# A change to a kernel

A Trainium2 kernel in raw Bass. Each change is traced through the code before it is run; then its result is given, and at the end why.

## The inputs

From the reference program:

~~~python
D_MODEL = 1024
BATCH = 1
SEQ = 1024
DEPTH = 1
DEC_BATCH = 1
DEC_SEQ = 512
PAST_LEN = 128
MIX_WIDTH = D_MODEL
HEAD_DIM = 64
D_FOURIER = MIX_WIDTH // 2
D_LRU = MIX_WIDTH - D_FOURIER
N_FOURIER_HEADS = D_FOURIER // HEAD_DIM
N_LRU_HEADS = D_LRU // HEAD_DIM
D_IN = D_FOURIER + 2 * D_LRU
CONV_WIDTH = 4
CONV_PAD_LEFT = 2
CONV_PAD_RIGHT = CONV_WIDTH - 1 - CONV_PAD_LEFT
LRU_C = 8.0
D_FF = 4 * D_MODEL
N_MOD = 6
EPS = 1e-6
kernel_name = "hybrid_fnet_rglru_adaln_encoder"
_drawn_inputs = setup_inputs
def setup_inputs(seed: int = 0) -> dict:
    key = jax.random.key(seed)
    ks = jax.random.split(key, 24)
    f32 = jnp.float32
    nrm = lambda k, shape, scale: (jax.random.normal(k, shape, f32) * scale).astype(f32)
    a0 = jax.random.uniform(ks[18], (DEPTH, 2, D_LRU), f32, 0.9, 0.999)
    return {
        "x_prompt": nrm(ks[0], (BATCH, SEQ, D_MODEL), 1.0),
        "x_sample": nrm(ks[1], (DEC_BATCH, DEC_SEQ, D_MODEL), 1.0),
        "c_prompt": nrm(ks[2], (BATCH, D_MODEL), 1.0),
        "c_sample": nrm(ks[3], (DEC_BATCH, D_MODEL), 1.0),
        "g_mix": 1.0 + nrm(ks[4], (DEPTH, D_MODEL), 0.02),
        "g_mlp": 1.0 + nrm(ks[5], (DEPTH, D_MODEL), 0.02),
        "w_mod": nrm(ks[6], (DEPTH, D_MODEL, N_MOD * D_MODEL), 0.5 * D_MODEL ** -0.5),
        "b_mod": nrm(ks[7], (DEPTH, N_MOD * D_MODEL), 0.02),
        "w_in": nrm(ks[8], (DEPTH, D_MODEL, D_IN), D_MODEL ** -0.5),
        "w_fourier": nrm(ks[9], (DEPTH, N_FOURIER_HEADS, HEAD_DIM, HEAD_DIM), HEAD_DIM ** -0.5),
        "conv_w": nrm(ks[10], (DEPTH, CONV_WIDTH, D_LRU), 0.5),
        "conv_b": nrm(ks[11], (DEPTH, D_LRU), 0.02),
        "w_rgate": nrm(ks[12], (DEPTH, 2, N_LRU_HEADS, HEAD_DIM, HEAD_DIM), HEAD_DIM ** -0.5),
        "b_rgate": nrm(ks[13], (DEPTH, 2, N_LRU_HEADS, HEAD_DIM), 0.02),
        "w_igate": nrm(ks[14], (DEPTH, 2, N_LRU_HEADS, HEAD_DIM, HEAD_DIM), HEAD_DIM ** -0.5),
        "b_igate": nrm(ks[15], (DEPTH, 2, N_LRU_HEADS, HEAD_DIM), 0.02),
        "lru_lambda": jnp.log(a0) - jnp.log1p(-a0),
        "w_out": nrm(ks[16], (DEPTH, MIX_WIDTH, D_MODEL), MIX_WIDTH ** -0.5),
        "w_ff1": nrm(ks[17], (DEPTH, D_MODEL, D_FF), D_MODEL ** -0.5),
        "w_ff2": nrm(ks[19], (DEPTH, D_FF, D_MODEL), D_FF ** -0.5),
        "g_final": 1.0 + nrm(ks[20], (D_MODEL,), 0.02),
    }
def setup_inputs(seed=0):
    import zlib
    import numpy as np
    out = dict(_drawn_inputs(seed))
    spreads = {}
    factors = {'g_mix': 8.0,
     'g_mlp': 18.057,
     'conv_b': 3.863,
     'b_rgate': 23.038,
     'b_igate': 8.0,
     'g_final': 8.049}
    for name, (base, spread) in spreads.items():
        noise = np.random.default_rng([zlib.crc32(name.encode()), seed]).standard_normal(out[name].shape)
        drawn = base * np.exp(spread * noise) if base else spread * noise
        out[name] = __import__('jax').numpy.asarray(drawn.astype(out[name].dtype))
    for name, factor in factors.items():
        out[name] = (out[name] * factor).astype(out[name].dtype)
    return out
~~~

## The kernel

This version passes the check below. Parts that the changes do not touch are left out, as marked.

~~~python
from contextlib import ExitStack
import numpy as np
import concourse.bass as bass
from concourse import mybir
F32 = mybir.dt.float32
F32R = mybir.dt.float32r
ALU = mybir.AluOpType
ACT = mybir.ActivationFunctionType
AX = mybir.AxisListType
P = 128
CH = 512
SEQS = (1024, 512)
OFFS = (0, 1024)
T = sum(SEQS)
NCH = T // CH
SEQ_OF = (0, 0, 1)
D = 1024
KD = D // P
DF = 512
FT = DF // P
# ... lines 21 to 28 left out
NTILE = 3 * FT
# ... lines 30 to 32 left out
NPAIR = NB // 2
GF = 4
# ... lines 35 to 56 left out
UPADW = UPAD[1] + PADL + SEQS[1] + PADR
# ... lines 58 to 69 left out
def build_encoder(nc, vec_d, xT_d, w_mod_d, w_mod1_d, w_in_d, w_gate_d, w_four_d, w_out_d, w_ff1_d, w_ff2_d,
# ... lines 71 to 76 left out
    def place(name, shape, dtype, offset):
        at[name] = offset
        return nc.alloc_sbuf_tensor_at(name, shape, dtype, offset=offset)
# ... lines 80 to 104 left out
    A0 = cur[0]
    QT = 4 * T
    HALF = FT * QT
    hi_f = place("hi_f", [P, NCH, FT, CH], F32R, A0)
    lo_f = place("lo_f", [P, NCH, FT, CH], F32R, A0 + HALF)
    hi_r = place("hi_r", [P, NCH, FT, CH], F32R, A0 + 2 * HALF)
    lo_r = place("lo_r", [P, NCH, FT, CH], F32R, A0 + 3 * HALF)
    X0 = A0 + 4 * HALF
    W0 = X0 + 2 * HALF
    x = place("x", [P, NCH, KD, CH], F32, X0)
    def hi(c, k):
        return (hi_f, hi_r)[k // FT][:, c, k % FT, :]
    def lo(c, k):
        return (lo_f, lo_r)[k // FT][:, c, k % FT, :]
    rr = place("rr", [P, T], F32, X0)
    ii = place("ii", [P, T], F32, X0 + QT)
    aa = place("aa", [P, T], F32, X0 + 2 * QT)
    qq = place("qq", [P, T], F32, X0 + 3 * QT)
    uc = place("uc", [P, T], F32, X0 + 4 * QT)
    hf = place("hf", [P, T], F32, X0 + 5 * QT)
    uc_hi = place("uc_hi", [P, T], F32R, X0 + 6 * QT)
    uc_lo = place("uc_lo", [P, T], F32R, X0 + 7 * QT)
    yr = place("yr", [P, FT, T], F32, W0)
    u_pad = place("u_pad", [P, UPADW], F32, W0 + HALF)
    s0 = W0 + HALF + (4 * UPADW + 31) // 32 * 32
    mod_raw = place("mod_raw", [P, 2, 2048], F32, s0)
    ab_hi = place("ab_hi", [P, 2, FT, P], F32R, s0)
    ab_lo = place("ab_lo", [P, 2, FT, P], F32R, s0 + 4096)
    a_f32 = place("a_f32", [P, FT, P], F32, s0 + 8192)
    mod_row = place("mod_row", [P, CH], F32, s0 + 16384)
    s1 = s0 + 16384 + 2048
    win_hi = [place(f"win_hi{i}", [P, KD, P], F32R, s1 + 8192 * i) for i in range(2)]
    win_lo = [place(f"win_lo{i}", [P, KD, P], F32R, s1 + 8192 * i + 4096) for i in range(2)]
    s2 = s1 + 16384
# ... lines 139 to 144 left out
    sq8 = place("sq8", [P, KD, CH], F32, W0)
    sq8_other = place("sq8_other", [P, KD, CH], F32, A0 + 16384)
    diag_first = place("diag_first", [P, CH], F32, W0 + 16384)
    rstd_sb = place("rstd_sb", [P, CH], F32, W0 + 18432)
    NQ = 4
    QF = D // NQ
    mod_first = [place(f"mod_first{q}", [P, 2, KD, QF], F32, o)
                 for q, o in enumerate((A0, A0 + 2 * HALF, A0 + 2 * HALF + 16384, s0))]
    wf_raw = place("wf_raw", [P, FT * P], F32, s3 + 4096)
    u_f = [place("u_f0", [P, T], F32, s0 + 10240), place("u_f1", [P, T], F32, W0 + HALF),
           place("u_f2", [P, T], F32, X0 + 6 * QT), place("u_f3", [P, T], F32, X0 + 7 * QT)]
    HT = T // 2
    HOFF = (0, SEQS[0] // 2)
    fold = [place(f"fold{f}", [P, 2, HT], F32, o) for f, o in enumerate((s3, X0 + 3 * QT, s3, s0 + 10240))]
    fold_at = (X0 + 4 * QT, A0 + 32768)
    fold_hi = [place(f"fold_hi{i}", [P, 2, HT], F32R, o) for i, o in enumerate(fold_at)]
    fold_lo = [place(f"fold_lo{i}", [P, 2, HT], F32R, o + QT) for i, o in enumerate(fold_at)]
# ... lines 162 to 174 stand in the diff
    wo_raw = [place(f"wo_raw{i}", [P, FT * P], F32, s3 + 2048 * i) for i in range(3)]
    tmp = [place(f"tmp{i}", [P, CH], F32, s3 + 2048 * i) for i in range(3)]
    assert s2 >= W0 + 65536
    n_acc = place("n_acc", [P, CH], F32, s2 + 2048)
    n_sq = tmp[:2]
    n_t = [place("n_t", [P, CH], F32, s2), tmp[2]]
    h2_f = place("h2_f", [P, NCH, FT, CH], F32, A0)
    h2_r = place("h2_r", [P, NCH, FT, CH], F32, A0 + 2 * HALF)
    lo2_f = place("lo2_f", [P, NCH, FT, CH], F32R, A0)
    hi2_f = place("hi2_f", [P, NCH, FT, CH], F32R, A0 + HALF)
    lo2_r = place("lo2_r", [P, NCH, FT, CH], F32R, A0 + 2 * HALF)
    hi2_r = place("hi2_r", [P, NCH, FT, CH], F32R, A0 + 3 * HALF)
    t1_at, t2_at, t12_at, t4_at = X0, X0 + 32768, X0 + 16384, W0 + 24576
    t1_s, t1_lo, t1_hi = (place(n, [P, FT, CH], dt, t1_at + o) for n, dt, o in (
        ("t1_s", F32, 0), ("t1_lo", F32R, 0), ("t1_hi", F32R, 8192)))
# ... lines 190 to 211 left out
    w1_raw = [place(f"w1_raw{b}", [P, FT * P], F32, W0 + 2048 * b) for b in range(4)]
    w1_hi = [place(f"w1_hi{i}", [P, FT * P], F32R, W0 + 8192 + 4096 * i) for i in range(4)]
    w1_lo = [place(f"w1_lo{i}", [P, FT * P], F32R, W0 + 10240 + 4096 * i) for i in range(4)]
    w1_s = [place(f"w1_s{i}", [P, FT * P], F32, W0 + 10240 + 4096 * i) for i in range(4)]
    w1_s2 = place("w1_s2", [P, FT * P], F32, W0 + 49152)
    hid_at = W0 + 51200
    hid = [place(f"hid{j}", [P, HTOK], F32, hid_at + 3072 * o) for j, o in enumerate((0, 5, 1, 6, 3, 4, 2))]
    assert t4_at + 24576 <= W0 + 49152 and hid_at + 7 * 3072 <= nc.sbuf_usable_end
    w2_raw = [place(f"w2_raw{i}", [P, GF, CH], F32, A0 + o) for i, o in enumerate((
        0, 16384, 40960, 65536, 8192, 122880))]
    w2_hi = [place(f"w2_hi{i}", [P, GF, CH], F32R, A0 + o) for i, o in enumerate((24576, 32768))]
    w2_lo = [place(f"w2_lo{i}", [P, GF, CH], F32R, A0 + o) for i, o in enumerate((49152, 57344))]
    hin_at = (A0 + 98304, A0 + 73728, A0 + 110592)
    hin = [place(f"hin{i}", [P, GF, HTOK], F32, o) for i, o in enumerate(hin_at)]
    hin_lo = [place(f"hin_lo{i}", [P, GF, HTOK], F32R, o) for i, o in enumerate(hin_at)]
    hin_hi = [place(f"hin_hi{i}", [P, GF, HTOK], F32R, o) for i, o in enumerate((
        A0 + 131072, A0 + 86016, hid_at))]
    x2 = place("x2", [P, KD, T], F32, W0)
# ... lines 230 to 276 left out
    in_mm = sem("in_mm")
# ... lines 278 to 287 left out
    fold_done = sem("fold_done")
# ... lines 289 to 292 left out
    pq_hi_done, pq_lo_done = sem("pq_hi_done"), sem("pq_lo_done")
# ... lines 294 to 298 left out
    tab_hi_done, tab_lo_done = sem("tab_hi_done"), sem("tab_lo_done")
    mixr_hi, mixr_lo = sem("mixr_hi"), sem("mixr_lo")
    mixf_hi, mixf_lo = sem("mixf_hi"), sem("mixf_lo")
    wo_hi_done, wo_lo_done = sem("wo_hi_done"), sem("wo_lo_done")
# ... lines 303 to 344 left out
    def norm_diag(n):
        return diag_first if n < NN else n_acc
    def chunk_of(n):
        return n if n < NN else ORDER[n - NN]
    def first_load(n):
        j, g = divmod(n, GF)
        return GF * sum(len(W2_PARTS[i]) for i in range(j)) + (g * len(W2_PARTS[j]) if g else 0)
    def sums_before(n):
        j, g = divmod(n, GF)
        return GF * sum(W2_ADDS[:j]) + (g * W2_ADDS[j] if g else 0)
    def loaded(m):
        return 16 * (m // RAWS + 1)
    def gates_after(j, c):
        f, r = divmod(NCH * j + c - (2 * NCH - 1), 2 * NCH)
        return (2 * f + r // 2, r % 2) if 0 <= f < FT and r < 4 else None
# ... lines 360 to 366 stand in the diff
    AB_AFTER = 2 * FT + 1
    block = ctx.enter_context(nc.Block())
    @block.sync
    def _(sp):
        sp.dma_start(vec[:], vec_d).then_inc(ld_vec, 16)
        for c in range(NCH):
            sp.dma_start(x[:, c, :, :], xT_d[:, c * CH:(c + 1) * CH].rearrange("(k p) n -> p k n", p=P)
                         ).then_inc(ld_x[c], 16)
        sp.dma_start(win_raw[:], w_in_d[TILES[0]]).then_inc(ld_win, 16)
        sp.dma_start(dft_head[:], dft_head_d).then_inc(ld_dft, 16)
        for q in range(NQ):
            sp.dma_start(mod_first[q][:].rearrange("p i k n -> p (i k n)"), w_mod1_d[q]).then_inc(ld_first[q], 16)
        def load_mod(s):
            r, k = divmod(s, KD)
            sp.wait_ge(mod_mm, mod_count(max(s - 2, KD - 1)))
# ... lines 382 to 384 left out
        for j in range(NTILE):
            if j + 1 < NTILE:
                sp.wait_ge(win_lo_done, j + 1)
                sp.dma_start(win_raw[:], w_in_d[TILES[j + 1]]).then_inc(ld_win, 16)
            for s in mod_steps_after(j):
                load_mod(s)
            if j % 2 == 1 and j // 2 + 1 < FT:
                f = j // 2 + 1
                sp.wait_ge(wg_lo_done, f)
                sp.dma_start(wg_raw[:], w_gate_d[f]).then_inc(ld_wg, 16)
            if j == 2 * FT - 1:
                sp.wait_ge(wg_lo_done, FT)
                sp.dma_start(wf_raw[:], w_four_d).then_inc(ld_wf, 16)
        sp.wait_ge(lru_done, FT)
        sp.dma_start(tab_raw[:], dft_seq_d).then_inc(ld_tab, 16)
        def load_wo(i):
            if i < 3:
                sp.wait_ge(fold_lo_done, 3)
            else:
                sp.wait_ge(wo_lo_done, i - 2)
            half, d = divmod(WO_ORDER[i], KD)
            k0 = FT * (1 - half)
            sp.dma_start(wo_raw[i % 3][:], w_out_d[d, :, k0 * P:(k0 + FT) * P]).then_inc(ld_wo[i % 3], 16)
        for i in range(16):
            load_wo(i)
        sp.wait_ge(mixf_hi, FT * NCH)
        sp.wait_ge(mixf_lo, FT * NCH)
        for c in range(NCH):
            sp.dma_start(x[:, c, :, :], xT_d[:, c * CH:(c + 1) * CH].rearrange("(k p) n -> p k n", p=P)
                         ).then_inc(ld_x[c], 16)
        def spill(i):
            c = ORDER[i]
            sp.wait_ge(out_evac, (i + 1) * KD)
            sp.dma_start(x_mid[:, c], x[:, c]).then_inc(st_x[c], 16)
        def load_w1(q, blocks):
            pair = JOBS[q][0]
            for b in blocks:
                half = b % 2
                src = w_ff1_d[(b // 2) * NPAIR + pair, :, half * FT * P:(half + 1) * FT * P]
# ... lines 424 to 431 left out
        def w2_freed(m):
            n = next(i for i in range(NSTEP) if first_load(i + 1) > m)
            j, g = divmod(n, GF)
# ... lines 435 to 444 left out
        def load_step(n):
            j, g = divmod(n, GF)
            for at, b in enumerate(W2_PARTS[j]):
# ... lines 448 to 452 left out
                if b < SUM1:
                    tiles = slice((b % 2) * NPAIR + GF * g, (b % 2) * NPAIR + GF * (g + 1))
                    src = w_ff2_d[tiles, :, (b // 2) * CH:(b // 2 + 1) * CH].rearrange("t p n -> p t n")
# ... lines 456 to 520 left out
    def _(pe):
# ... lines 522 to 537 left out
        def mod_step(s):
            r, k = divmod(s, KD)
# ... lines 540 to 562 left out
        def first_tile(q):
            pe.wait_ge(win_lo_done, 1)
            for c in range(NCH):
# ... lines 566 to 569 left out
                if q == NQ - 1:
                    m.then_inc(in_mm, 1)
# ... lines 572 to 577 left out
        def in_tile(j, c):
# ... lines 579 to 587 left out
            m.then_inc(in_mm, 1)
        def gates(g, gate):
            f, d = divmod(g, 2)
# ... lines 591 to 619 left out
        for j in range(NTILE):
# ... lines 621 to 636 left out
        BE, BT = 3, 5
        def pq(f):
            if f == 0:
                pe.wait_ge(in_evac, NCH * NTILE)
                pe.wait_ge(ab_set, 1)
            pe.wait_ge(fold_lo_done, f + 1)
            for i, parts in enumerate((((0, 0),), ((1, 0),), ((0, 1), (1, 1)))):
                after(pe, pq_lo_done, 3 * (f - 1) + i + 1)
                for t, s in parts:
                    for n in range(SEQS[s] // 2 // P):
                        cols = slice(HOFF[s] + n * P, HOFF[s] + (n + 1) * P)
                        o = (n + 2 * s * t) * P
                        m = three(bank[i][:, o:o + P], fold_hi[f % 2][:, t, cols], fold_lo[f % 2][:, t, cols],
                                  ab_hi[:, t, f, :], ab_lo[:, t, f, :], True, True)
                m.then_inc(pq_mm, 1)
        def edge_products():
            pe.wait_ge(mod_cols, NQ + 2)
            pe.wait_ge(edge_done, FT)
            for f in range(FT):
                m = pe.matmul(bank[NBK][:, 4 * f:4 * f + 4], a_f32[:, f, :], edge[:, f, :], start=True, stop=True)
            m.then_inc(edge_mm, 1)
        def eo(f):
            b = f % 2
            for t in range(2):
                pe.wait_ge(pq_lo_done, 3 * f + t + 1)
                pe.wait_ge(tab_lo_done, 4 * (t + 1))
                after(pe, eo_done, 3 * (f - 1) + 1)
                for n in range(4):
# ... lines 665 to 685 stand in the diff
                q = half * KD + d
# ... lines 687 to 700 stand in the diff
            out_half(0, d, 1, d, False, True).then_inc(out_mm, 1)
        pe.wait_ge(mixf_lo, FT * NCH)
        for i in range(1, NCH):
            for d in range(KD):
                n = (i - 1) * KD + d
                pe.wait_ge(out_evac, n % 6 + 1 if n < 6 else KD + n - 5)
                out_half(ORDER[i], d, 0, n % 6, True, False)
                out_half(ORDER[i], d, 1, n % 6, False, True).then_inc(out_mm, 1)
                if d == 0:
                    if i == 1:
                        pe.wait_ge(out_evac, KD)
                    norm_sum(NN + i - 1)
                elif d == 1:
                    norm_spread(NN + i - 1)
        def three_more(out, w_hi, w_lo, v_hi, v_lo, first, last):
            pe.matmul(out, w_lo, v_hi, start=first, stop=False, skip_group_check=True)
            pe.matmul(out, w_hi, v_lo, start=False, stop=False, skip_group_check=True)
# ... lines 718 to 769 left out
        def ff2_step(n):
            j, g = divmod(n, GF)
            pe.wait_ge(w2_lo_done, n + 1)
            pe.wait_ge(hin_lo_done, n + 1)
            for u, k in enumerate(BANK_ORDER):
# ... lines 775 to 782 left out
                for i, (dd, o, size) in enumerate(BANKS[k]):
# ... lines 784 to 799 left out
    def _(act):
        def square(n, k):
# ... lines 802 to 810 left out
            else:
                if n == NN and k == 0:
                    act.wait_ge(wo_lo_done, 16)
# ... lines 814 to 824 left out
        def split_win_hi(j):
            act.wait_ge(ld_win, 16 * (j + 1))
            if j >= 2:
                act.wait_ge(in_mm, NCH * (j - 1))
            act.activation(win_hi[j % 2][:].rearrange("p k m -> p (k m)"), win_raw[:], ACT.Copy
                           ).then_inc(win_hi_done, 1)
        def split_wg_hi(f):
            act.wait_ge(ld_wg, 16 * (f + 1))
            after(act, gate_mm, 4 * NCH * f)
            act.activation(wg_hi[:].rearrange("p g m -> p (g m)"), wg_raw[:], ACT.Copy).then_inc(wg_hi_done, 1)
# ... lines 835 to 845 left out
        act.activation(rstd_sb[:], norm_bank(1)[:], ACT.Copy).then_inc(rstd_copied, 1)
        split_win_hi(0)
        def mod_copy(n):
            act.wait_ge(mod_mm, n + 1 if n < NQ else mod_count((n - NQ + 2) * KD - 1))
            after(act, mod_tr, n)
            act.activation(mod_row[:], bank[MB][:], ACT.Copy).then_inc(mod_rows, 1)
# ... lines 852 to 875 left out
        def evac_in(j):
            for c in range(NCH):
                n = NCH * j + c
                act.wait_ge(in_mm, n + 1)
                src = bank[n % 4][:]
                cols = slice(c * CH, (c + 1) * CH)
                if j < 2 * FT and j % 2 == 0:
# ... lines 883 to 885 left out
                    act.activation(u_pad[:, o:o + CH], src, ACT.Copy).then_inc(in_evac, 1)
                elif j < 2 * FT:
                    act.activation(yr[:, j // 2, cols], src, ACT.Gelu_apprx_tanh).then_inc(in_evac, 1)
                else:
# ... lines 890 to 896 left out
                    act.activation(u_f[f][:, cols], src, ACT.Copy).then_inc(in_evac, 1)
                if c == 1 and 0 < j < NTILE - 1:
# ... lines 899 to 911 left out
                elif n >= 2 * NCH and gates_after(*divmod(n - 1, NCH)):
                    lru_sqrt(gates_after(*divmod(n - 1, NCH))[0])
                if (j, c) in ((4, 0), (8, 0)):
                    mod_copy(NQ + j // 4 - 1)
        def gate_sigmoids(g, gate):
            f, d = divmod(g, 2)
# ... lines 918 to 924 left out
        def lru_coefficients(g):
            f, d = divmod(g, 2)
# ... lines 927 to 938 left out
        def fold_split_hi(f):
            act.wait_ge(fold_done, f + 1)
            if f > 1:
                act.wait_ge(pq_mm, 3 * (f - 1))
            elif f == 1:
                act.wait_ge(in_mm, NCH * NTILE)
            else:
                act.wait_ge(lru_done, FT)
            act.activation(fold_hi[f % 2][:].rearrange("p t n -> p (t n)"),
                           fold[f][:].rearrange("p t n -> p (t n)"), ACT.Copy).then_inc(fold_hi_done, 1)
        for j in range(NTILE):
            evac_in(j)
            if j == NTILE - 2:
                fold_split_hi(0)
            if j == AB_AFTER:
                act.wait_ge(ab_mm, 1)
                act.activation(a_f32[:].rearrange("p f m -> p (f m)"), bank[GB[0]][:], ACT.Copy)
                act.activation(ab_hi[:, 0].rearrange("p f m -> p (f m)"), bank[GB[0]][:], ACT.Copy)
                act.activation(ab_hi[:, 1].rearrange("p f m -> p (f m)"), bank[GB[1]][:], ACT.Copy
                               ).then_inc(ab_act, 1)
        def split_wo_hi(i):
# ... lines 960 to 972 stand in the diff
        def pq_split_hi(f):
# ... lines 974 to 984 stand in the diff
        def edge_out():
            act.wait_ge(edge_mm, 1)
            src = bank[NBK][:, 0:4 * FT].rearrange("p (f e) -> p f e", e=4)
            for s in range(2):
                for sign in range(2):
# ... lines 990 to 996 stand in the diff
            m.then_inc(yf_edge, 1)
        def copy_e(f):
            act.wait_ge(bias_done, 1)
            for s in range(2):
                act.wait_ge(eo_mm, 2 * f + s + 1)
                after(act, eo_done, 3 * (f - 1) + 1 + 2 * s)
                src = bank[3][:] if s == 0 else bank[5][:, 0:256]
                h = SEQS[s] // 2
# ... lines 1005 to 1038 stand in the diff
            s = SEQ_OF[c]
            for k in tiles:
                m = n * KD + k
                act.wait_ge(xn_done, xn_count(n) + k + 1)
                act.activation((h2_f, h2_r)[k // FT][:, c, k % FT, :], n_t[k % 2][:], ACT.Identity,
                               bias=mod[:, SHIFT2, k, s:s + 1]).then_inc(hhi_done, 1)
        def token_hi(i, part):
            v, v_hi, _ = token_operand(i, part)
            if i in (P1, P2, P3):
                act.wait_ge(hhi_done, (2 * NN if part else NN + (2 if i == P3 else 1)) * KD)
            else:
                act.wait_ge(op_sum, 4 * part + {P5: 1, P6: 2, P7: 3, P4: 4}[i])
            act.activation(v_hi, v, ACT.Copy).then_inc(op_hi[i], 1)
        def split_w1_hi(q, i):
            o = 7 * q + i
            if o < 4:
# ... lines 1055 to 1064 left out
            act.activation(w1_hi[o % 4][:], src[:], ACT.Copy).then_inc(w1_hi_done, 1)
        def ff1_out(q, i, j, step):
# ... lines 1067 to 1071 left out
            act.activation(hid[j][:, c0:c1], ps[:, buf + c0:buf + c1], ACT.Relu if i == P4 else ACT.Copy
# ... lines 1073 to 1100 left out
        def split_w2_hi(n):
# ... lines 1102 to 1111 left out
            act.activation(w2_hi[n % 2][:], w2_raw[m % RAWS][:], ACT.Copy).then_inc(w2_hi_done, 1)
        def split_hin_hi(n):
# ... lines 1114 to 1121 left out
            act.activation(hin_hi[n % 3][:], hin[n % 3][:], ACT.Copy).then_inc(hin_hi_done, 1)
# ... lines 1123 to 1193 left out
    def _(dve):
# ... lines 1195 to 1199 left out
        def add_square(n, k):
            i = adds_v(n) + add_order(n).index(k)
# ... lines 1202 to 1267 left out
        def mod_quarter_columns(q):
            dve.wait_ge(mod_tr, q + 1)
            tiles = slice(2 * q, 2 * q + 2)
            src = bank[NBK][:, 0:8].rearrange("p (i k s) -> p i k s", i=2, k=2)
            bm = vec[:, V_BMOD:V_BMOD + 2 * KD].rearrange("p (i k) -> p i k", i=2)
            for s in range(2):
                m = dve.tensor_tensor(mod[:, 0:2, tiles, s], src[:, :, :, s], bm[:, :, tiles], ALU.add)
            m.then_inc(mod_cols, 1)
            dve.wait_ge(mod_cols, q + 1)
            for s in range(2):
                m = dve.scalar_tensor_tensor(amp1[:, tiles, s], mod[:, SCALE1, tiles, s], 1.0,
                                             vec[:, V_GMIX + 2 * q:V_GMIX + 2 * q + 2], ALU.add, ALU.mult)
            m.then_inc(amp_set, 1)
        def first_split(q):
            for c in range(NCH):
# ... lines 1283 to 1288 left out
                dve.tensor_tensor(lo(c, k), x[:, c, k, :], hi(c, k), ALU.subtract).then_inc(hlo_done, 1)
# ... lines 1290 to 1315 left out
        def conv_split():
            chain(dve.tensor_copy(uc_hi[:], uc[:]))
            dve.tensor_tensor(uc_lo[:], uc[:], uc_hi[:], ALU.subtract).then_inc(conv_done, 1)
# ... lines 1319 to 1326 left out
        def lru_group(g):
            f, d = divmod(g, 2)
# ... lines 1329 to 1337 left out
            if d == 1:
# ... lines 1339 to 1341 left out
                dve.tensor_tensor(yr[:, f, :], yr[:, f, :], hf[:], ALU.mult).then_inc(lru_done, 1)
# ... lines 1343 to 1362 left out
        for t in range(2):
            m = dve.tensor_tensor(ab_lo[:, t].rearrange("p f m -> p (f m)"), bank[GB[t]][:],
                                  ab_hi[:, t].rearrange("p f m -> p (f m)"), ALU.subtract)
        m.then_inc(ab_set, 1)
        def edges(f):
            dve.wait_ge(in_evac, NCH * (2 * FT + f + 1))
            for s in range(2):
                u = u_f[f][:, OFFS[s]:OFFS[s] + SEQS[s]]
                dve.tensor_copy(edge[:, f, 2 * s:2 * s + 1], u[:, SEQS[s] // 2:SEQS[s] // 2 + 1])
                m = dve.tensor_reduce(alt[:, s, :], u.rearrange("p (n t) -> p t n", t=2), AX.X, ALU.add)
            chain(m)
            for s in range(2):
                m = dve.tensor_tensor(edge[:, f, 2 * s + 1:2 * s + 2], alt[:, s, 0:1], alt[:, s, 1:2], ALU.subtract)
            m.then_inc(edge_done, 1)
            dve.wait_ge(edge_done, f + 1)
        def make_fold(f):
# ... lines 1379 to 1381 left out
            elif f == 2:
                dve.wait_ge(fold_lo_done, 1)
            elif f == 3:
                dve.wait_ge(fold_done, 1)
            for s in range(2):
                h, o, fo = SEQS[s] // 2, OFFS[s], HOFF[s]
                u = u_f[f]
                mirror = u[:, o + 2 * h - 1:o + h:-1]
                dve.tensor_tensor(fold[f][:, 0, fo + 1:fo + h], u[:, o + 1:o + h], mirror, ALU.add)
                dve.tensor_tensor(fold[f][:, 1, fo + 1:fo + h], u[:, o + 1:o + h], mirror, ALU.subtract)
                dve.tensor_copy(fold[f][:, 0, fo:fo + 1], u[:, o:o + 1])
                m = dve.memset(fold[f][:, 1, fo:fo + 1], 0.0)
            m.then_inc(fold_done, 1)
        def fold_split_lo(f):
            dve.wait_ge(fold_hi_done, f + 1)
# ... lines 1397 to 1406 stand in the diff
                dve.wait_ge(pq_hi_done, 3 * f + i + 1)
                dve.scalar_tensor_tensor(pq_lo[b][:, i, :], bank[i][:], SEQS[0 if i < 2 else 1] ** -0.5,
                                         pq_hi[b][:, i, :], ALU.mult, ALU.subtract).then_inc(pq_lo_done, 1)
        def unfold(f):
            for s in range(2):
                h = SEQS[s] // 2
                o = OFFS[s]
                dve.wait_ge(e_done, 4 * f + 2 * s + 2)
                dve.wait_ge(eo_mm, 2 * f + s + 1)
                odd = bank[4][:] if s == 0 else bank[5][:, 256:512]
                m = dve.tensor_tensor(yf[:, f, o:o + h], e_sb[s][:, 0:h], odd[:, 0:h], ALU.subtract)
                if s == 0:
                    m = dve.tensor_tensor(yf[:, f, o + 2 * h - 1:o + h:-1], e_sb[s][:, 1:h], odd[:, 1:h], ALU.add)
                    m.then_inc(eo_done, 1)
                else:
                    m.then_inc(eo_done, 1)
                    dve.tensor_tensor(yf[:, f, o + 2 * h - 1:o + h:-1], e_sb[s][:, 1:h], odd[:, 1:h], ALU.add
                                      ).then_inc(eo_done, 1)
        edges(0)
        make_fold(0)
        edges(1)
        make_fold(1)
# ... lines 1429 to 1454 stand in the diff
                dve.tensor_tensor(lo_f[:, c, f, :], yf[:, f, c * CH:(c + 1) * CH], hi_f[:, c, f, :],
                                  ALU.subtract).then_inc(mixf_lo, 1)
        def norm_apply(n, tiles=range(KD)):
            c = chunk_of(n)
            s = SEQ_OF[c]
            dve.wait_ge(norm_bc, n + 1)
            for k in tiles:
                if k >= 2:
                    dve.wait_ge(hhi_done, n * KD + k - 1)
                dve.scalar_tensor_tensor(n_t[k % 2][:], x[:, c, k, :], amp2[:, k, s:s + 1], norm_bank(n)[:],
                                         ALU.mult, ALU.mult).then_inc(xn_done, 1)
        def token_sum(step, part):
            v = {i: token_operand(i, part)[0] for i in range(7)}
            dve.wait_ge(hhi_done, (2 * NN - 1 + part) * KD)
            after(dve, op_sum, 4 * part + step - 1)
            if step == 1:
                dve.wait_ge(st_x[1 if part else 0], 16)
                m = dve.tensor_tensor(v[P5], v[P7], v[P1], ALU.subtract)
            elif step == 2:
                if part == 0:
                    dve.wait_ge(st_x[2], 16)
                m = dve.tensor_tensor(v[P6], v[P3], v[P5], ALU.subtract)
            elif step == 3:
                m = dve.tensor_tensor(v[P7], v[P3], v[P7], ALU.subtract)
            else:
                dve.wait_ge(out_mm, 3 * KD if part else 2 * KD + 6)
                m = dve.tensor_tensor(v[P4], v[P2], v[P6], ALU.subtract)
            m.then_inc(op_sum, 1)
        def token_lo(i, part):
# ... lines 1484 to 1486 left out
            dve.tensor_tensor(v_lo, v, v_hi, ALU.subtract).then_inc(op_lo[i], 1)
# ... lines 1488 to 1514 left out
        def hid_out(q, step):
# ... lines 1516 to 1540 left out
            elif step == T1:
                dve.wait_ge(hid_step, at + B12)
                after(dve, st_hid[S_T1], 16 * q)
                m = dve.tensor_tensor(slot[S_T1][:, cols], slot[S_T3][:, cols], slot[S_B11][:, cols], ALU.subtract)
            elif step == T3:
                dve.wait_ge(hid_step, at + T1)
                m = dve.tensor_tensor(slot[S_T3][:, cols], slot[S_B22][:, cols], slot[S_T3][:, cols], ALU.subtract)
            elif step == T2:
                after(dve, st_hid[S_T2], 16 * q)
                m = dve.tensor_tensor(slot[S_T2][:, cols], slot[S_B22][:, cols], slot[S_T1][:, cols], ALU.subtract)
            else:
# ... lines 1552 to 1554 left out
                m = dve.tensor_tensor(slot[S_T4][:, cols], slot[S_B21][:, cols], slot[S_T2][:, cols], ALU.subtract)
            m.then_inc(hid_step, 1)
        def w2_add(n):
# ... lines 1558 to 1563 left out
            if j == 1:
                dve.tensor_tensor(raw[0], raw[0], raw[1], ALU.add).then_inc(w2_sum, 1)
                dve.wait_ge(w2_sum, sums_before(n) + 1)
                dve.tensor_tensor(raw[2], raw[0], raw[2], ALU.subtract).then_inc(w2_sum, 1)
            elif j in (2, 6):
                dve.tensor_tensor(raw[0], raw[0], raw[1], ALU.subtract).then_inc(w2_sum, 1)
        def hin_split_lo(n):
            dve.wait_ge(hin_hi_done, n + 1)
            dve.tensor_tensor(hin_lo[n % 3][:].rearrange("p t n -> p (t n)"),
                              hin[n % 3][:].rearrange("p t n -> p (t n)"),
                              hin_hi[n % 3][:].rearrange("p t n -> p (t n)"), ALU.subtract).then_inc(hin_lo_done, 1)
        def ff2_out(j, u):
            rows, half = W2_OUT[j]
# ... lines 1577 to 1580 left out
            for dd, o, size in BANKS[BANK_ORDER[u]]:
                d = FT * rows + dd
                c = slice(half * HTOK + o, half * HTOK + o + size)
                s = SEQ_OF[2] if half and o == 0 else SEQ_OF[0]
# ... lines 1585 to 1599 left out
        def final(h, tiles):
            dve.wait_ge(norm_bc, 2 * NN + h + 1)
            for d in tiles:
# ... lines 1603 to 1632 left out
        for n in range(NSTEP):
            j, g = divmod(n, GF)
# ... lines 1635 to 1664 left out
    def _(pool):
# ... lines 1666 to 1676 left out
        def split_win_lo(j):
            pool.wait_ge(win_hi_done, j + 1)
            pool.tensor_tensor(win_lo[j % 2][:].rearrange("p k m -> p (k m)"), win_raw[:],
                               win_hi[j % 2][:].rearrange("p k m -> p (k m)"), ALU.subtract
# ... lines 1681 to 1693 left out
        split_win_lo(0)
        for q in range(NQ):
            if q == NQ - 1:
                split_win_lo(1)
            for c in range(NCH):
                k = 2 * q + 1
                pool.wait_ge(hhi_done, (q * NCH + c) * 2 + 2)
                pool.tensor_tensor(lo(c, k), x[:, c, k, :], hi(c, k), ALU.subtract).then_inc(hlo_done_p, 1)
        def split_wg_lo(f):
            pool.wait_ge(wg_hi_done, f + 1)
            pool.tensor_tensor(wg_lo[:].rearrange("p g m -> p (g m)"), wg_raw[:],
                               wg_hi[:].rearrange("p g m -> p (g m)"), ALU.subtract).then_inc(wg_lo_done, 1)
        split_wg_lo(0)
        for j in range(NTILE):
            if j + 1 < NTILE and j > 0:
# ... lines 1709 to 1715 stand in the diff
        for i in range(16):
            pool.wait_ge(wo_hi_done, i + 1)
            pool.tensor_tensor(wo_lo[WO_ORDER[i]][:].rearrange("p k m -> p (k m)"), wo_raw[i % 3][:],
                               wo_hi[WO_ORDER[i]][:].rearrange("p k m -> p (k m)"), ALU.subtract
                               ).then_inc(wo_lo_done, 1)
        def token_lo(i, part):
            v, v_hi, v_lo = token_operand(i, part)
            pool.wait_ge(op_hi[i], part + 1)
            pool.wait_ge(op_sum, 4 * part + {P1: 1, P7: 3, P3: 3, P4: 4}[i])
            pool.tensor_tensor(v_lo, v, v_hi, ALU.subtract).then_inc(op_lo[i], 1)
        def w1_add(q, i):
            o = 7 * q + i
            if i != P6:
                if o < 4:
                    pool.wait_ge(out_mm, 2 * KD + 3)
                else:
                    pool.wait_ge(ff1_mm, o - 3)
            if i == P5:
                pool.wait_ge(ld_w1[A21], 16 * (q + 1))
                pool.wait_ge(ld_w1[A22], 16 * (q + 1))
                m = pool.tensor_tensor(w1_s[o % 4][:], w1_raw[A21][:], w1_raw[A22][:], ALU.add)
            elif i == P6:
# ... lines 1738 to 1743 left out
                m = pool.tensor_tensor(w1_s2[:], w1_s[(o - 1) % 4][:], w1_raw[A11][:], ALU.subtract)
            elif i == P7:
                m = pool.tensor_tensor(w1_s[o % 4][:], w1_raw[A11][:], w1_raw[A21][:], ALU.subtract)
            else:
                pool.wait_ge(ld_w1[A12], 16 * (q + 1))
                pool.wait_ge(w1_sum, 4 * q + 2)
                m = pool.tensor_tensor(w1_s[o % 4][:], w1_raw[A12][:], w1_s2[:], ALU.subtract)
            m.then_inc(w1_sum, 1)
        def w1_split_lo(q, i):
# ... lines 1753 to 1757 left out
            pool.tensor_tensor(w1_lo[o % 4][:], src[:], w1_hi[o % 4][:], ALU.subtract).then_inc(w1_lo_done, 1)
        def w2_split_lo(n):
# ... lines 1760 to 1763 left out
            pool.tensor_tensor(w2_lo[n % 2][:].rearrange("p t n -> p (t n)"),
                               w2_raw[m % RAWS][:].rearrange("p t n -> p (t n)"),
                               w2_hi[n % 2][:].rearrange("p t n -> p (t n)"), ALU.subtract).then_inc(w2_lo_done, 1)
# ... lines 1767 to 1791 left out
def kernel(**inputs):
# ... lines 1793 to 1807 left out
    w_in = a["w_in"][0].reshape(KD, P, NTILE, P).transpose(2, 1, 0, 3).reshape(NTILE, P, KD * P)
# ... lines 1809 to 1817 left out
    for t, m in enumerate((np.cos(th), np.sin(th))):
# ... lines 1819 to 1837 left out
~~~

## The check

Each version is built for the chip and then run in the instruction-level simulator with its race detector on. The run must end, and the outputs must be finite and agree with the reference within bounds. A version can fail by a data race, a semaphore race, a deadlock, NaN or inf, wrong values, a read of memory that it has not written, or a refusal by the build. The simulator fills memory that was never written with NaN and refuses most reads of bytes that still belong to an earlier tile.

## Change 1, to the kernel above

~~~diff
--- before.py
+++ after.py
@@ -162,13 +162,14 @@
     tab_hi = place("tab_hi", [P, 2, 4, CH], F32R, A0)
     tab_lo = place("tab_lo", [P, 2, 4, CH], F32R, A0 + 16384)
     tab_raw = place("tab_raw", [P, 8, CH], F32, X0)
-    pq_at = (s1, W0 + 12288)
-    pq_hi = [place(f"pq_hi{i}", [P, 3, CH], F32R, o) for i, o in enumerate(pq_at)]
-    pq_lo = [place(f"pq_lo{i}", [P, 3, CH], F32R, o + 6144) for i, o in enumerate(pq_at)]
+    pq_hi = [place(f"pq_hi{i}", [P, 3, CH], F32R, o) for i, o in enumerate((s0 + 16384, s1 + 10240))]
+    pq_lo = [place(f"pq_lo{i}", [P, 3, CH], F32R, o) for i, o in enumerate((s0 + 16384 + 6144, W0 + HALF))]
+    even_hi = place("even_hi", [P, 2, 2, CH // 2], F32R, A0 + 45056)
+    even_lo = place("even_lo", [P, 2, 2, CH // 2], F32R, X0 + 6 * QT)
     e_sb = [place(f"e_sb{i}", [P, CH], F32, s2 + 2048 * i) for i in range(2)]
     yf = place("yf", [P, FT, T], F32, X0)
-    WO_ORDER = (0, 1, 2, 4, 5, 3, 11, 6, 7, 12, 13, 14, 15, 8, 9, 10)
-    wo_slot = dict(zip(WO_ORDER, (0, 1, 2, 6, 7, 8, 9, 10, 11, 12, 13, 14, 15, 3, 4, 5)))
+    WO_ORDER = (0, 1, 2, 8, 9, 10, 3, 11, 6, 7, 12, 13, 4, 5, 14, 15)
+    wo_slot = dict(zip(WO_ORDER, (0, 1, 2, 3, 4, 5, 8, 9, 10, 11, 12, 13, 6, 7, 14, 15)))
     wo_at = [W0 + 4096 * wo_slot[q] for q in range(16)]
     wo_hi = [place(f"wo_hi{q}", [P, FT, P], F32R, o) for q, o in enumerate(wo_at)]
     wo_lo = [place(f"wo_lo{q}", [P, FT, P], F32R, o + 2048) for q, o in enumerate(wo_at)]
@@ -360,7 +361,6 @@
     def mod_steps_after(j):
         return range(KD + 2 * j, KD + 2 * j + 2) if j < KD else ()
     LRU_ALL = 2 * FT
-    MIX_ORDER = (2, 3, 0, 1)
     def mod_count(s):
         return NQ + s - KD + 1
     MOD_AFTER = {(5, 0): 1, (9, 1): 2}
@@ -665,21 +665,17 @@
                     m = three(bank[BE + t][:], pq_hi[b][:, t, n * P:(n + 1) * P], pq_lo[b][:, t, n * P:(n + 1) * P],
                               tab_hi[:, t, n, :], tab_lo[:, t, n, :], n == 0, n == 3)
             m.then_inc(eo_mm, 1)
+            if f == 0:
+                edge_products()
+                pe.wait_ge(tab_lo_done, 10)
             pe.wait_ge(pq_lo_done, 3 * f + 3)
             after(pe, eo_done, 3 * f)
             for t in range(2):
                 for n in range(2):
                     w = slice((2 * t + n) * P, (2 * t + n + 1) * P)
                     m = three(bank[BT][:, t * 256:(t + 1) * 256], pq_hi[b][:, 2, w], pq_lo[b][:, 2, w],
-                              tab_hi[:, t, n, ::2], tab_lo[:, t, n, ::2], n == 0, n == 1)
+                              even_hi[:, t, n, :], even_lo[:, t, n, :], n == 0, n == 1)
             m.then_inc(eo_mm, 1)
-        pq(0)
-        for f in range(FT):
-            if f + 1 < FT:
-                pq(f + 1)
-            if f == 0:
-                edge_products()
-            eo(f)
         def out_half(c, d, half, b, first, last):
             for kk in range(FT):
                 k = FT * (1 - half) + kk
@@ -687,14 +683,25 @@
                 m = three(bank[b][:], wo_hi[q][:, kk, :], wo_lo[q][:, kk, :], hi(c, k), lo(c, k),
                           first and kk == 0, last and kk == FT - 1)
             return m
-        pe.wait_ge(mixr_lo, FT * NCH)
-        for d in range(KD):
+        def out_first(d):
+            pe.wait_ge(mixr_lo, FT * NCH)
             if d == BE:
                 pe.wait_ge(eo_done, 3 * FT)
             if d == NBK:
                 pe.wait_ge(yf_edge, 1)
+            if d < BE:
+                pe.wait_ge(pq_lo_done, 3 * (FT - 1) + d + 1)
             pe.wait_ge(wo_lo_done, WO_ORDER.index(d) + 1)
             out_half(0, d, 0, d, True, False)
+        pq(0)
+        for f in range(FT):
+            if f + 1 < FT:
+                pq(f + 1)
+            else:
+                out_first(0)
+            eo(f)
+        for d in range(1, KD):
+            out_first(d)
         for d in range(KD):
             pe.wait_ge(wo_lo_done, WO_ORDER.index(KD + d) + 1)
             pe.wait_ge(mixf_lo, FT)
@@ -960,13 +967,12 @@
             act.wait_ge(ld_wo[i % 3], 16 * (i // 3 + 1))
             if i == 0:
                 act.wait_ge(mixr_lo, FT * NCH)
-                act.wait_ge(fold_done, 2)
-            elif i == 4:
+            elif i == 6:
                 act.wait_ge(pq_mm, 3 * FT)
                 act.wait_ge(fold_lo_done, FT)
             elif i == 9:
                 act.wait_ge(eo_mm, 2 * (FT - 1))
-            elif i == 13:
+            elif i == 12:
                 act.wait_ge(eo_mm, 2 * FT)
             act.activation(wo_hi[WO_ORDER[i]][:].rearrange("p k m -> p (k m)"), wo_raw[i % 3][:], ACT.Copy
                            ).then_inc(wo_hi_done, 1)
@@ -974,11 +980,11 @@
             b = f % 2
             if f == 0:
                 act.wait_ge(in_mm, NCH * NTILE)
-            elif f == 1:
-                act.wait_ge(mixr_lo, FT * NCH // 2)
-            else:
+            elif f > 1:
                 act.wait_ge(eo_mm, 2 * (f - 1))
             for i in range(3):
+                if f == 0:
+                    table_hi((i,))
                 act.wait_ge(pq_mm, 3 * f + i + 1)
                 act.activation(pq_hi[b][:, i, :], bank[i][:], ACT.Copy,
                                scale=SEQS[0 if i < 2 else 1] ** -0.5).then_inc(pq_hi_done, 1)
@@ -990,7 +996,7 @@
                     m = act.activation(bias_e[:, :, s, sign], src[:, :, 2 * s], ACT.Copy,
                                        scale=SEQS[s] ** -0.5 * (1 - 2 * sign))
             m.then_inc(bias_done, 1)
-            act.wait_ge(tab_lo_done, 8)
+            act.wait_ge(tab_lo_done, 10)
             for s in range(2):
                 m = act.activation(yf[:, :, OFFS[s] + SEQS[s] // 2], src[:, :, 2 * s + 1], ACT.Copy,
                                    scale=SEQS[s] ** -0.5)
@@ -1005,34 +1011,47 @@
                 for sign in range(2):
                     act.activation(e_sb[s][:, sign:h:2], src[:, sign::2], ACT.Identity,
                                    bias=bias_e[:, f, s, sign:sign + 1]).then_inc(e_done, 1)
+        def table_hi(rows):
+            for i in rows:
+                act.activation(tab_hi[:, i // 4, i % 4, :], tab_raw[:, i, :], ACT.Copy).then_inc(tab_hi_done, 1)
+        def table_even_hi():
+            for t in range(2):
+                act.activation(even_hi[:, t], tab_raw[:, 4 * t:4 * t + 2, ::2], ACT.Copy).then_inc(tab_hi_done, 1)
+        def mix_split_hi(f):
+            for c in range(NCH):
+                act.activation(hi_r[:, c, f, :], yr[:, f, c * CH:(c + 1) * CH], ACT.Copy).then_inc(mixr_hi, 1)
         fold_split_hi(1)
         act.wait_ge(ld_tab, 16)
         act.wait_ge(in_mm, NCH * NTILE)
-        def table_hi(rows):
-            for i in rows:
-                act.activation(tab_hi[:, i // 4, i % 4, :], tab_raw[:, i, :], ACT.Copy).then_inc(tab_hi_done, 1)
-        table_hi(range(4))
         pq_split_hi(0)
+        table_hi(range(3, 4))
+        fold_split_hi(2)
         table_hi(range(4, 8))
-        for f in range(FT):
-            if f + 2 < FT:
-                fold_split_hi(f + 2)
-            if f + 1 < FT:
-                pq_split_hi(f + 1)
-            if f == 0:
-                edge_out()
-            if f == FT - 1:
-                for i in range(9, 13):
-                    split_wo_hi(i)
-            copy_e(f)
-            if f in (1, 2):
-                for i in range(4 * (f - 1), 4 + 5 * (f - 1)):
-                    split_wo_hi(i)
+        table_even_hi()
+        pq_split_hi(1)
+        mix_split_hi(0)
+        edge_out()
+        copy_e(0)
+        mix_split_hi(1)
+        pq_split_hi(2)
+        fold_split_hi(3)
+        mix_split_hi(2)
+        copy_e(1)
+        mix_split_hi(3)
+        pq_split_hi(3)
+        for i in range(3):
+            split_wo_hi(i)
+        copy_e(2)
+        for i in range(3, 9):
+            split_wo_hi(i)
+        copy_e(3)
+        for i in range(9, 12):
+            split_wo_hi(i)
         act.wait_ge(eo_done, 3 * FT)
         for c in range(NCH):
             for f in range(FT):
                 act.activation(hi_f[:, c, f, :], yf[:, f, c * CH:(c + 1) * CH], ACT.Copy).then_inc(mixf_hi, 1)
-        for i in range(13, 16):
+        for i in range(12, 16):
             split_wo_hi(i)
         def modulate(n, tiles=range(KD)):
             c = chunk_of(n)
@@ -1397,10 +1416,6 @@
             dve.tensor_tensor(fold_lo[f % 2][:].rearrange("p t n -> p (t n)"),
                               fold[f][:].rearrange("p t n -> p (t n)"),
                               fold_hi[f % 2][:].rearrange("p t n -> p (t n)"), ALU.subtract).then_inc(fold_lo_done, 1)
-        def mix_split_hi(tiles):
-            for f in tiles:
-                for c in range(NCH):
-                    dve.tensor_copy(hi_r[:, c, f, :], yr[:, f, c * CH:(c + 1) * CH]).then_inc(mixr_hi, 1)
         def pq_split_lo(f):
             b = f % 2
             for i in range(3):
@@ -1429,26 +1444,30 @@
         fold_split_lo(0)
         edges(2)
         make_fold(2)
-        dve.wait_ge(in_mm, NCH * NTILE)
-        mix_split_hi(MIX_ORDER[:2])
-        fold_split_lo(1)
-        def table_lo(rows):
-            for i in rows:
+        def table_lo():
+            for i in range(8):
                 dve.wait_ge(tab_hi_done, i + 1)
                 dve.tensor_tensor(tab_lo[:, i // 4, i % 4, :], tab_raw[:, i, :], tab_hi[:, i // 4, i % 4, :],
                                   ALU.subtract).then_inc(tab_lo_done, 1)
-        table_lo(range(3))
+            for t in range(2):
+                dve.wait_ge(tab_hi_done, 8 + t + 1)
+                dve.tensor_tensor(even_lo[:, t], tab_raw[:, 4 * t:4 * t + 2, ::2], even_hi[:, t], ALU.subtract
+                                  ).then_inc(tab_lo_done, 1)
+        dve.wait_ge(in_mm, NCH * NTILE)
+        edges(3)
+        fold_split_lo(1)
         pq_split_lo(0)
-        table_lo(range(3, 8))
-        mix_split_hi(MIX_ORDER[2:])
-        edges(3)
+        table_lo()
+        pq_split_lo(1)
+        fold_split_lo(2)
+        unfold(0)
         make_fold(3)
-        for f in range(FT):
-            if f + 2 < FT:
-                fold_split_lo(f + 2)
-            if f + 1 < FT:
-                pq_split_lo(f + 1)
-            unfold(f)
+        pq_split_lo(2)
+        fold_split_lo(3)
+        unfold(1)
+        pq_split_lo(3)
+        unfold(2)
+        unfold(3)
         for c in range(NCH):
             for f in range(FT):
                 dve.wait_ge(mixf_hi, c * FT + f + 1)
@@ -1709,7 +1728,7 @@
                 split_win_lo(j + 1)
             if j % 2 == 0 and 0 < j < 2 * FT:
                 split_wg_lo(j // 2)
-        for i, (f, c) in enumerate((f, c) for f in MIX_ORDER for c in range(NCH)):
+        for i, (f, c) in enumerate((f, c) for f in range(FT) for c in range(NCH)):
             pool.wait_ge(mixr_hi, i + 1)
             pool.tensor_tensor(lo_r[:, c, f, :], yr[:, f, c * CH:(c + 1) * CH], hi_r[:, c, f, :],
                                ALU.subtract).then_inc(mixr_lo, 1)
~~~

### Trace

1. The diff in order.
   - Placement: `pq_hi`/`pq_lo` move, `even_hi`/`even_lo` are new, and `WO_ORDER` and the slot tuple change. `MIX_ORDER` goes.
   - PE: `edge_products()` and a wait on `tab_lo_done` 10 enter `eo(0)`. Bank 5 products read the even tables. The loop of first `out_half` calls becomes `out_first(d)`, with d=0 before `eo(3)`.
   - ACT: waits change in `split_wo_hi`, `pq_split_hi` and `edge_out`. Table rows interleave with `pq_split_hi(0)`, `mix_split_hi` arrives, and the order is unrolled.
   - DVE: it loses the mix splits, gains two even subtractions, and is unrolled. Pool: order (f, c) from f=0.

2. Addresses. QT=6144, HALF=24576, X0=A0+98304, s1=s0+18432, s2=s0+34816.
   - `pq_hi0` is s0+16384..22528, `pq_lo0` s0+22528..28672, `pq_hi1` s0+28672..34816, which ends at s2, where `e_sb` begins. `pq_lo1` is W0+24576..30720, the bytes of `u_f1`, below s0.
   - `even_hi` is A0+45056..49152, between `fold_lo1` (ends 45056) and `hi_r` (starts 49152). `even_lo` is X0+36864..40960, inside `u_f2`, above `fold_lo0` (ends X0+36864) and below `u_f3` (X0+43008). No two live neighbours overlap.

3. Old contents under `pq`. `pq_hi0` covers `mod_row` and `win_hi0`. Does a late transpose still read `mod_row`? The last copy is at (8,0) and `MOD_AFTER` ends at (9,1), before the products of tile 11. ACT waits `in_mm` NCH*NTILE=36, and the Trainium skill's TensorE page states that matmuls complete in program order. The same wait frees both `win` pairs for `pq_lo0` and `pq_hi1`, so removing the `mixr_lo` wait at f=1 is covered: `yr` is no longer underneath.

4. Can `even_lo` overwrite `u_f2` while `make_fold(2)` reads it? Both are DVE. The first even subtraction waits `tab_hi_done` 9. ACT reaches that increment after `fold_split_hi(2)`, which waits `fold_done` 3. `edges(2)` ends on `edge_done` 3. `pq_lo1` over `u_f1` waits `pq_hi_done` 4, also past `fold_done` 3. Both overlays have a semaphore path, not merely queue order.

5. Even table values. For t=1, `tab_raw[:, 4:6, ::2]` is [P,2,256], the rows `tab_hi[:, 1, 0:2]` came from; output shapes match, and `even_hi[:, t, n, :]` equals the former `tab_hi[:, t, n, ::2]`. Before the bank 5 products PE waits `tab_lo_done` 10 = 8 rows + 2. ACT and DVE may read and write SBUF with strides. The values are unchanged.

6. `yf` over `tab_raw` and `fold1`. `edge_out` writes all four f columns after `tab_lo_done` 10, and each even subtraction follows its ACT read through `tab_hi_done`. `fold1` lies under f=3; ACT has already passed `pq_mm` 6, which needs `fold_lo_done` 2. `unfold(0)` waits `e_done` 2, which follows `edge_out` on ACT. No unread table byte is overwritten.

7. ACT now reads `yr`. Is the last DVE multiply ordered? `fold_split_hi(0)` takes the else branch, `act.wait_ge(lru_done, FT)`, earlier on this queue. `hi_r` was last read by the input products, covered by `in_mm` 36. ACT increments `mixr_hi` with f 0,1,2,3 and c inside; Pool's item i=0 is (0,0), i=5 is (1,2), i=11 is (3,2). The orders agree.

8. Weight slots. The new map gives q0→0, q1→1, q2→2, q8→3, q9→4, q10→5, q3→8, q11→9, q6→10, q7→11, q12→12, q13→13, q4→6, q5→7, q14→14, q15→15. The old zip gives the same q→slot map, so later overlays of W0 that wait on `out_mm` counts keep their meaning. Only the order of writes changes.

9. Waits against that order.
   - i=0..5 use slots 0..5, all in `yr`: `mixr_lo` 12 covers them, and the dropped `fold_done` 2 protected nothing in those slots.
   - i=6..8 use slots 8..10 over `ab`, `a_f32` and `fold3`: `pq_mm` 12 and `fold_lo_done` 4; `edge_products` precedes `pq(2)` on PE.
   - i=9..11 use slots 11..13 over `pq_hi0`/`pq_lo0`: last used in `eo(2)`, `eo_mm` 6.
   - i=12..15 use slots 6, 7, 14, 15 over `pq_lo1`, `ab_hi`, `pq_lo0`, `pq_hi1`: `eo_mm` 8. With UPADW near 1542 the slot edges sit about 32 bytes off the `pq` edges; the exact padding is in a left-out line, but slot 11 to slot 13 end at W0+57344 = s0+26592, well inside `pq_lo0` and clear of `pq_hi1` at s0+28672.

10. `wo_raw` loads for i<3 wait `fold_lo_done` 3, and `fold2` shares s3. DVE now does `fold_split_lo(2)` before `unfold(0)`; `fold3` is elsewhere. Later loads wait `wo_lo_done` i-2, which suits i%3 reuse.

11. Deadlock walk, beginning.
   - `pq(0)` needs `fold_lo_done` 1 and in-evacuation 36; both arrive. ACT: row 0, `pq_mm` 1, row 1, 2, row 2, 3, row 3, `fold_split_hi(2)` with `fold_done` 3 already made.
   - DVE: `edges(3)`, `fold_split_lo(1)`, `pq_split_lo(0)`, tables. PE `pq(1)` then gives `pq_mm` 6 for `pq_split_hi(1)`.
   - `eo(0)` gives `eo_mm` 1; `edge_products` needs `edge_done` 4, which DVE made before the tables. `edge_out` and `copy_e(0)` run, then `unfold(0)` gives `eo_done` 3.

12. Middle and end.
   - `pq(2)` needs `fold_lo_done` 3, issued before `unfold(0)`. `pq_split_hi(2)` needs `eo_mm` 2. `make_fold(3)` does not depend on ACT's `pq_split_hi(2)`, so `fold_split_hi(3)` gets `fold_done` 4. `eo(1)`, `copy_e(1)`; `pq(3)` needs `fold_lo_done` 4, which needs only `pq_hi_done` 9 and `fold_hi_done` 4.
   - `eo(2)` follows `pq(3)`, then `out_first(0)`: `mixr_lo` 12 and `wo_lo_done` 1 come from ACT work placed before `copy_e(2)`. `eo(3)` needs `eo_done` 9 from `unfold(2)`, fed by `copy_e(2)`.
   - `out_first(4)` needs `wo_lo_done` 13, whose ACT split follows the `mixf_hi` copies; those need `eo_done` 12 and no output product. The chain ends without a cycle.

13. PSUM. Does `out_first(0)` strike bank 0 while the f=3 split reads it? It waits `pq_lo_done` 9+0+1=10, the DVE read of bank 0 that follows ACT's. d=1 and 2 wait 11 and 12; d=3 waits `eo_done` 12; `NBK` waits `yf_edge`. `edge_products` sits between closed bank 3/4 groups and the opening of bank 5, in its own bank.

14. Reuse of `pq_lo`. `pq_split_lo(2)` waits `pq_hi_done` 7, which ACT gives after `eo_mm` 2; f=3 goes through `eo_mm` 4. `hi_f`/`lo_f` over the tables, `fold1` and `even_hi` follow `eo_done` 12, and the `x` reload over `even_lo` follows `mixf_hi` 12. All readers are finished.

15. Weighing: no fault stands. The riskiest new access is `even_lo` in the bytes of `u_f2`, closed by `dve.wait_ge(tab_hi_done, 8 + t + 1)` through ACT's `fold_done` wait. The remaining doubt is unseen uses of moved names. The forecast is a pass.

Verdict before the run: it passes the check (chance of passing: 88 in 100).

### Result

The version passed the check. It also gave the right result on a Trainium2 chip.

## Why change 1 passed

A near version read memory that it had not written, or went out of bounds:

~~~text
RuntimeError: Attempt to read data for sbuf tensor wo_hi14_144 (id: 101) accessed memory that's potentially conflicting with
  - t4_s_185 (line 79, 
~~~

From that version to this one:

~~~diff
--- before.py
+++ after.py
@@ -169,5 +169,6 @@
     e_sb = [place(f"e_sb{i}", [P, CH], F32, s2 + 2048 * i) for i in range(2)]
     yf = place("yf", [P, FT, T], F32, X0)
-    wo_slot = (0, 1, 2, 3, 4, 5, 8, 9, 10, 11, 12, 13, 14, 15, 6, 7)
+    WO_ORDER = (0, 1, 2, 8, 9, 10, 3, 11, 6, 7, 12, 13, 4, 5, 14, 15)
+    wo_slot = dict(zip(WO_ORDER, (0, 1, 2, 3, 4, 5, 8, 9, 10, 11, 12, 13, 6, 7, 14, 15)))
     wo_at = [W0 + 4096 * wo_slot[q] for q in range(16)]
     wo_hi = [place(f"wo_hi{q}", [P, FT, P], F32R, o) for q, o in enumerate(wo_at)]
@@ -402,5 +403,5 @@
             else:
                 sp.wait_ge(wo_lo_done, i - 2)
-            half, d = divmod(i, KD)
+            half, d = divmod(WO_ORDER[i], KD)
             k0 = FT * (1 - half)
             sp.dma_start(wo_raw[i % 3][:], w_out_d[d, :, k0 * P:(k0 + FT) * P]).then_inc(ld_wo[i % 3], 16)
@@ -691,5 +692,5 @@
             if d < BE:
                 pe.wait_ge(pq_lo_done, 3 * (FT - 1) + d + 1)
-            pe.wait_ge(wo_lo_done, d + 1)
+            pe.wait_ge(wo_lo_done, WO_ORDER.index(d) + 1)
             out_half(0, d, 0, d, True, False)
         pq(0)
@@ -703,5 +704,5 @@
             out_first(d)
         for d in range(KD):
-            pe.wait_ge(wo_lo_done, KD + d + 1)
+            pe.wait_ge(wo_lo_done, WO_ORDER.index(KD + d) + 1)
             pe.wait_ge(mixf_lo, FT)
             out_half(0, d, 1, d, False, True).then_inc(out_mm, 1)
@@ -974,5 +975,5 @@
             elif i == 12:
                 act.wait_ge(eo_mm, 2 * FT)
-            act.activation(wo_hi[i][:].rearrange("p k m -> p (k m)"), wo_raw[i % 3][:], ACT.Copy
+            act.activation(wo_hi[WO_ORDER[i]][:].rearrange("p k m -> p (k m)"), wo_raw[i % 3][:], ACT.Copy
                            ).then_inc(wo_hi_done, 1)
         def pq_split_hi(f):
@@ -1734,6 +1735,6 @@
         for i in range(16):
             pool.wait_ge(wo_hi_done, i + 1)
-            pool.tensor_tensor(wo_lo[i][:].rearrange("p k m -> p (k m)"), wo_raw[i % 3][:],
-                               wo_hi[i][:].rearrange("p k m -> p (k m)"), ALU.subtract
+            pool.tensor_tensor(wo_lo[WO_ORDER[i]][:].rearrange("p k m -> p (k m)"), wo_raw[i % 3][:],
+                               wo_hi[WO_ORDER[i]][:].rearrange("p k m -> p (k m)"), ALU.subtract
                                ).then_inc(wo_lo_done, 1)
         def token_lo(i, part):
~~~

The easiest place to break was the output-weight map. `wo_at` is `W0 + 4096 * wo_slot[q]`, and `t4_at` is `W0 + 24576`, the start of slot 6. Later, `token_sum` step 4 for part 0 waits `out_mm` for `2 * KD + 6`, or 22. That covers two chunks and d=0 to 5 of the third, so q=6, 7, 14 and 15 may still be needed.

The near version used `(0, 1, 2, 3, 4, 5, 8, 9, 10, 11, 12, 13, 14, 15, 6, 7)` indexed by q, which puts q=14 in slot 6 and q=15 in slot 7. Its message names a read of `wo_hi14` in conflict with `t4_s`. The writer is likely that step 4 subtraction, since the message names no instruction and the `t4_s` placement is left out.

This version changes the write order through `WO_ORDER` but keeps each weight's address: `dict(zip(WO_ORDER, (0, 1, 2, 3, 4, 5, 8, 9, 10, 11, 12, 13, 6, 7, 14, 15)))` gives q=4→6, q=5→7, q=14→14, q=15→15, as before the change. Slots 6 and 7 then hold weights finished at 22. The rule comes from the code (a weight's bytes must outlive its last product), and the message confirms it.

The trace in hindsight. The forecast was right. Step 8 decided it: recounting all sixteen pairs gives the same map in both versions, so later overlays of W0 keep their meaning. It did not follow the overlay to `t4_at` and the count of 22, so the sharpest risk was closed in general terms, and step 15 ranked `even_lo` as riskiest instead.

One false detail, in step 14: "over the tables, `fold1` and `even_hi`". `fold1` is at X0+18432; the buffers under `lo_f` are `fold_hi1` and `fold_lo1`, from A0+32768 to A0+45056. The ordering there still holds.

Steps 3, 9 and 13 rest partly on left-out lines (`MOD_AFTER` use, padding, the `NBK` value). The result settles the doubt about unseen uses of moved names for this version.

To carry over. When the order of preparing weights changes in memory that later tiles reuse, recompute each weight's slot by name and compare its last product with the wait that guards the next tile in those bytes.
